# Expert 0 gate/up matmuls finished bank by bank, with the vector clamps started per bank and the PE hook schedule adjusted

A Trainium2 kernel in raw Bass, reviewed for correctness before it was run.

## The reference

~~~python
import math
import jax, jax.numpy as jnp
from jax import lax
import numpy as np
D_MODEL = 1024
BATCH = 1
SEQ = 256
DEPTH = 1
N_META = 16
CONV_W = D_MODEL // 2
CONV_GROUPS = 8
LRU_W = D_MODEL // 2
LRU_HEADS = 8
D_MIX = CONV_W + LRU_W
D_IN = 2 * CONV_W + 2 * LRU_W
CONV_K = 31
LRU_CONV_K = 4
RG_C = 8.0
N_EXPERTS = 32
TOP_K = 4
D_EXPERT = D_MODEL
SWIGLU_ALPHA = 1.702
SWIGLU_LIMIT = 7.0
NORM_EPS = 1e-6
LN_EPS = 1e-5
kernel_name = "hymba_conformer_rglru_moe_block"
def rms_norm(x, g):
    x32 = x.astype(jnp.float32)
    y = x32 * lax.rsqrt(jnp.mean(x32 * x32, axis=-1, keepdims=True) + NORM_EPS)
    return (y * g.astype(jnp.float32)).astype(x.dtype)
def layer_norm(x, g, b):
    x32 = x.astype(jnp.float32)
    mu = jnp.mean(x32, axis=-1, keepdims=True)
    xc = x32 - mu
    y = xc * lax.rsqrt(jnp.mean(xc * xc, axis=-1, keepdims=True) + LN_EPS)
    return (y * g.astype(jnp.float32) + b.astype(jnp.float32)).astype(x.dtype)
def causal_depthwise_conv(x, w, b):
    k = w.shape[0]
    xp = jnp.pad(x, ((0, 0), (k - 1, 0), (0, 0)))
    y = lax.conv_general_dilated(
        xp, w[:, None, :].astype(x.dtype), window_strides=(1,), padding="VALID",
        dimension_numbers=("NWC", "WIO", "NWC"), feature_group_count=x.shape[-1])
    return y + b.astype(x.dtype)
def conformer_conv_group(val, gate, dw_w, dw_b, ln_g, ln_b):
    u = val * jax.nn.sigmoid(gate)
    u = causal_depthwise_conv(u, dw_w, dw_b)
    u = layer_norm(u, ln_g, ln_b)
    return jax.nn.silu(u)
def _lru_combine(left, right):
    a1, b1 = left
    a2, b2 = right
    return a1 * a2, a2 * b1 + b2
def rg_lru(x, w_a, b_a, w_x, b_x, lam):
    bsz, t, c = x.shape
    xh = x.reshape(bsz, t, LRU_HEADS, c // LRU_HEADS)
    r = jax.nn.sigmoid(jnp.einsum("bthi,hij->bthj", xh, w_a).reshape(bsz, t, c) + b_a)
    i = jax.nn.sigmoid(jnp.einsum("bthi,hij->bthj", xh, w_x).reshape(bsz, t, c) + b_x)
    r32 = r.astype(jnp.float32)
    log_a = -RG_C * r32 * jax.nn.softplus(-lam.astype(jnp.float32))
    a = jnp.exp(log_a)
    mult = jnp.sqrt(-jnp.expm1(2.0 * log_a))
    is_start = (jnp.arange(t) == 0)[None, :, None]
    mult = jnp.where(is_start, 1.0, mult)
    bterm = mult * (i.astype(jnp.float32) * x.astype(jnp.float32))
    _, h = lax.associative_scan(_lru_combine, (a, bterm), axis=1)
    return h.astype(x.dtype)
def griffin_group(xin, gin, conv_w, conv_b, w_a, b_a, w_x, b_x, lam):
    y = jax.nn.gelu(gin, approximate=True)
    u = causal_depthwise_conv(xin, conv_w, conv_b)
    u = rg_lru(u, w_a, b_a, w_x, b_x, lam)
    return u * y
def moe_ffn(u, w_router, b_router, w_gu, b_gu, w_down, b_down):
    bsz, t, d = u.shape
    tok = u.reshape(bsz * t, d)
    logits = (tok @ w_router + b_router).astype(jnp.float32)
    vals, idx = lax.top_k(logits, TOP_K)
    wts = jax.nn.softmax(vals, axis=-1)
    gates = jnp.einsum("nk,nke->ne", wts, jax.nn.one_hot(idx, N_EXPERTS, dtype=jnp.float32))
    gates = gates.astype(tok.dtype)
    def expert_step(acc, xs):
        wgu, bgu, wd, bd, g = xs
        hgu = tok @ wgu + bgu
        x_glu = jnp.minimum(hgu[:, 0::2], SWIGLU_LIMIT)
        x_lin = jnp.clip(hgu[:, 1::2], -SWIGLU_LIMIT, SWIGLU_LIMIT)
        act = x_glu * jax.nn.sigmoid(SWIGLU_ALPHA * x_glu) * (x_lin + 1.0)
        out = act @ wd + bd
        return acc + g[:, None] * out, None
    acc, _ = lax.scan(expert_step, jnp.zeros_like(tok), (w_gu, b_gu, w_down, b_down, gates.T))
    return acc.reshape(bsz, t, d)
def setup_inputs(seed: int = 0) -> dict:
    key = jax.random.key(seed)
    ks = jax.random.split(key, 24)
    f32 = jnp.float32
    L = DEPTH
    nrm = lambda k, shape, fan_in: jax.random.normal(k, shape, f32) * (fan_in ** -0.5)
    small = lambda k, shape, s=0.02: jax.random.normal(k, shape, f32) * s
    blk = LRU_W // LRU_HEADS
    u = jax.random.uniform(ks[14], (L, LRU_W), f32, 0.9, 0.999)
    a0 = u ** (1.0 / RG_C)
    lam = jnp.log(a0) - jnp.log1p(-a0)
    return {
        "x": jax.random.normal(ks[0], (BATCH, SEQ, D_MODEL), f32),
        "meta_tokens": jax.random.normal(ks[1], (N_META, D_MODEL), f32),
        "g_mix": 1.0 + small(ks[2], (L, D_MODEL)),
        "w_in": nrm(ks[3], (L, D_MODEL, D_IN), D_MODEL),
        "conv_dw_w": nrm(ks[4], (L, CONV_K, CONV_W), CONV_K),
        "conv_dw_b": small(ks[5], (L, CONV_W)),
        "conv_ln_g": 1.0 + small(ks[6], (L, CONV_W)),
        "conv_ln_b": small(ks[7], (L, CONV_W)),
        "lru_conv_w": nrm(ks[8], (L, LRU_CONV_K, LRU_W), LRU_CONV_K),
        "lru_conv_b": small(ks[9], (L, LRU_W)),
        "lru_wa": nrm(ks[10], (L, LRU_HEADS, blk, blk), blk),
        "lru_ba": small(ks[11], (L, LRU_W)),
        "lru_wx": nrm(ks[12], (L, LRU_HEADS, blk, blk), blk),
        "lru_bx": small(ks[13], (L, LRU_W)),
        "lru_lambda": lam,
        "w_out": nrm(ks[15], (L, D_MIX, D_MODEL), D_MIX),
        "g_ffn": 1.0 + small(ks[16], (L, D_MODEL)),
        "w_router": nrm(ks[17], (L, D_MODEL, N_EXPERTS), D_MODEL),
        "b_router": small(ks[18], (L, N_EXPERTS), 0.01),
        "w_gate_up": nrm(ks[19], (L, N_EXPERTS, D_MODEL, 2 * D_EXPERT), D_MODEL),
        "b_gate_up": small(ks[20], (L, N_EXPERTS, 2 * D_EXPERT)),
        "w_down": nrm(ks[21], (L, N_EXPERTS, D_EXPERT, D_MODEL), D_EXPERT),
        "b_down": small(ks[22], (L, N_EXPERTS, D_MODEL)),
        "g_final": 1.0 + small(ks[23], (D_MODEL,)),
    }
def reference(x, meta_tokens, g_mix, w_in, conv_dw_w, conv_dw_b, conv_ln_g, conv_ln_b,
              lru_conv_w, lru_conv_b, lru_wa, lru_ba, lru_wx, lru_bx, lru_lambda, w_out,
              g_ffn, w_router, b_router, w_gate_up, b_gate_up, w_down, b_down, g_final):
    bsz = x.shape[0]
    meta = jnp.broadcast_to(meta_tokens[None].astype(x.dtype), (bsz, N_META, D_MODEL))
    h = jnp.concatenate([meta, x], axis=1)
    for l in range(DEPTH):
        u = rms_norm(h, g_mix[l])
        z = u @ w_in[l]
        c_val, c_gate, r_x, r_gate = jnp.split(
            z, [CONV_W, 2 * CONV_W, 2 * CONV_W + LRU_W], axis=-1)
        conv_out = conformer_conv_group(c_val, c_gate, conv_dw_w[l], conv_dw_b[l],
                                        conv_ln_g[l], conv_ln_b[l])
        lru_out = griffin_group(r_x, r_gate, lru_conv_w[l], lru_conv_b[l], lru_wa[l], lru_ba[l],
                                lru_wx[l], lru_bx[l], lru_lambda[l])
        mix = jnp.concatenate([conv_out, lru_out], axis=-1)
        h = h + mix @ w_out[l]
        u = rms_norm(h, g_ffn[l])
        h = h + moe_ffn(u, w_router[l], b_router[l], w_gate_up[l], b_gate_up[l],
                        w_down[l], b_down[l])
    h = rms_norm(h, g_final)
    return h[:, N_META:]
_drawn_inputs = setup_inputs
def setup_inputs(seed=0):
    import zlib
    import numpy as np
    out = dict(_drawn_inputs(seed))
    spreads = {}
    factors = {'lru_ba': 14.985, 'lru_bx': 10.75, 'b_gate_up': 5.563, 'b_down': 6.398, 'g_final': 8.45}
    for name, (base, spread) in spreads.items():
        noise = np.random.default_rng([zlib.crc32(name.encode()), seed]).standard_normal(out[name].shape)
        drawn = base * np.exp(spread * noise) if base else spread * noise
        out[name] = __import__('jax').numpy.asarray(drawn.astype(out[name].dtype))
    for name, factor in factors.items():
        out[name] = (out[name] * factor).astype(out[name].dtype)
    return out
~~~

## The kernel before

This version passed the check below.

Parts that the change does not touch are left out, as marked.

~~~python
import concourse.bass as bass
from concourse import mybir
from concourse.alu_op_type import AluOpType as ALU
from contextlib import ExitStack
import numpy as np
f32 = mybir.dt.float32
bf16 = mybir.dt.bfloat16
i32 = mybir.dt.int32
ACT = mybir.ActivationFunctionType
AX = mybir.AxisListType
P = 128
D = 1024
KD = D // P
META = 16
SEQ = 256
T = META + SEQ
TT = SEQ // P
CW = 512
CC = CW // P
TAPS = 31
POOL_TAPS = (9, 10, 10, 11)
PROD = 4
LTAPS = 4
NE = 32
TOPK = 4
F2 = 2 * D
SLOTS = 64
EXTRA = SEQ // SLOTS - 1
CAND = EXTRA * NE
XCOLS = 16
ITEMS = NE + XCOLS
TURN = 10
LIST = 2
FINE = 6
SP_EXP, SP_DONE = 3, 24
NEG_EPS, LN_EPS = 1e-6, 1e-5
V_CW, V_CB, V_LG, V_LB, V_LW, V_LCB, V_BA, V_BX = 0, 31, 32, 33, 34, 38, 39, 40
NV = 41
NG = 2 * KD
GP = 4
PK = KD // GP
C_ID, C_TRI, C_SLOT = 0, P, 2 * P
C_TRI96 = 3 * P
C_RR = C_TRI96 + CAND
C_THRB = C_RR + P
C_SEL = C_THRB + P
C_IOTA = C_SEL + NE + 1
C_EID = C_IOTA + XCOLS
C_THRC = C_EID + 1
C_COLS = C_THRC + 1
# ... lines 51 to 66 left out
def build(nc, x, meta, g_mix, w_in, cdw, cdb, clg, clb, lcw, lcb, lwa, lba, lwx, lbx, lam,
          w_out, g_ffn, w_router, b_router, w_gu, b_gu, w_dn, b_dn, g_final, const, out):
    ctx = ExitStack()
    with ctx:
        def sb(name, cols, dt=f32):
            return ctx.enter_context(nc.sbuf_tensor(name, [P, cols], dt))
        def sem(name):
            return ctx.enter_context(nc.semaphore(name))
        gu_ring = ctx.enter_context(nc.sbuf_tensor("gu_ring", [P, 2, KD, F2], f32))
        dn_odd = ctx.enter_context(nc.sbuf_tensor("dn_odd", [P, KD // 2, D], f32))
        dn_ring = ctx.enter_context(nc.sbuf_tensor("dn_ring", [P, KD, D], f32))
        xh = ctx.enter_context(nc.sbuf_tensor("xh", [P, TT, D], f32))
# ... lines 79 to 87 left out
        wr = ctx.enter_context(nc.sbuf_tensor("wr", [P, KD, NE], f32))
# ... lines 89 to 194 left out
        gfin_rows = tails[NE:NE + 2, :]
        outb = gu_ring[:, 1, 2, :].rearrange("p (t d) -> p t d", t=TT)
        sqb = gu_ring[:, 1, 3, :].rearrange("p (t d) -> p t d", t=TT)
        pair = [ctx.enter_context(nc.psum_tensor(f"bank{i}", [P, 1024], f32)) for i in range(2)]
        bank = [pair[i // 2][:, 512 * (i % 2):512 * (i % 2) + 512] for i in range(4)]
        bank += [ctx.enter_context(nc.psum_tensor(f"bank{i}", [P, 512], f32)) for i in range(4, 8)]
        accb = [[bank[0], bank[1]], [bank[2], bank[3]]]
        gub = [bank[4], bank[5]]
        tb, db = bank[6], bank[7]
        lgn = bank[5][:, 0:2 * (NE + 1)].rearrange("p (t e) -> p t e", t=TT)
        def tap_sum(c, i):
            return bank[4 + c][:, SEQ * i:SEQ * (i + 1)]
        def first_part(i):
            return (db if i % 2 else tb)[:, P * (i // 2):P * (i // 2 + 1)]
        def hacc(d):
            return bank[d % 4][:, SEQ * (d // 4):SEQ * (d // 4 + 1)]
# ... lines 211 to 223 left out
        tail_q = [sem("tail_q0"), sem("tail_q1")]
        gu_used = [sem("gu_used0"), sem("gu_used1")]
        row_in, row_used = [sem(f"row_in{j}") for j in range(GP)], sem("row_used")
        last_in = [sem("last_in0"), sem("last_in1")]
        dn_used = sem("dn_used")
        wout_used = sem("wout_used")
        dv = sem("dve_step")
        bd_zero, wr_ok = sem("bd_zero"), sem("wr_ok")
        set_ok, g_ps, g_ok, vecT, vec_ok = sem("set_ok"), sem("g_ps"), sem("g_ok"), sem("vecT"), sem("vec_ok")
        sq0_ok, ms_ok, rt_ok, dg_ok, rb_ps = sem("sq0_ok"), sem("ms_ok"), sem("rt_ok"), sem("dg_ok"), sem("rb_ps")
        xT_ps, xT_dve, xT_act, uT_ok = sem("xT_ps"), sem("xT_dve"), sem("xT_act"), sem("uT_ok")
        zg_ps, z_ps, zg_act, z_dve, zx_act, zr_act = (sem(n) for n in ("zg_ps", "z_ps", "zg_act", "z_dve", "zx_act", "zr_act"))
        tap_act, rx_zero = sem("tap_act"), sem("rx_zero")
        prod_act, sum_pool = sem("prod_act"), sem("sum_pool")
        sp_act, sp_pool = sem("sp_act"), sem("sp_pool")
        lu_ok, lg_ps, lg_act, lr_act, la_act = sem("lu_ok"), sem("lg_ps"), sem("lg_act"), sem("lr_act"), sem("la_act")
        sq_ok, rinv_ok = sem("sq_ok"), sem("rinv_ok")
        yc_ok, mean_ps, xc_ok, sq2_ok, var_ps = (sem(n) for n in ("yc_ok", "mean_ps", "xc_ok", "sq2_ok", "var_ps"))
        lns_ok, yn_ok = sem("lns_ok"), sem("yn_ok")
        mixc_ok, mixl_ok, h_ps, h_ok = sem("mixc_ok"), sem("mixl_ok"), sem("h_ps"), sem("h_ok")
        hsq_ok, lgp_ps, lgT_ok, lgn_ps = sem("hsq_ok"), sem("lgp_ps"), sem("lgT_ok"), sem("lgn_ps")
        rt2_ok, rinv2_ok, back_ps, xn_ok = sem("rt2_ok"), sem("rinv2_ok"), sem("back_ps"), sem("xn_ok")
        ex_in, ex_ok, mask_ok, pos_ps = sem("ex_in"), sem("ex_ok"), sem("mask_ok"), sem("pos_ps")
        x_dve, x_pe, fx_ok, q_ok = sem("x_dve"), sem("x_pe"), sem("fx_ok"), sem("q_ok")
        oh_ok, gath_ps, xg_ok = sem("oh_ok"), sem("gath_ps"), sem("xg_ok")
        xgc_ok, xgT_ps = sem("xgc_ok"), sem("xgT_ps")
        first_ps, first_ok, sqs_ok = sem("first_ps"), sem("first_ok"), sem("sqs_ok")
        glu_ok, gu_read, sg_ok, act_ok = sem("glu_ok"), sem("gu_read"), sem("sg_ok"), sem("act_ok")
        gT_ps, gT_ok, aT_ps, aT_ok = sem("gT_ps"), sem("gT_ok"), sem("aT_ps"), sem("aT_ok")
        y_ps, y_ok = sem("y_ps"), sem("y_ok")
        tail_in, gfin_in, fin_dve, fin_sq, fin_ev, bd_ps, ms3_ok, rt3_ok, inv3_ok, out_ok, out_act, out_done = (
            sem(n) for n in ("tail_in", "gfin_in", "fin_dve", "fin_sq", "fin_ev", "bd_ps", "ms3_ok", "rt3_ok", "inv3_ok",
                             "out_ok", "out_act", "out_done"))
        w_in_v = w_in[0].rearrange("(k p) (b c n) -> p k b c n", p=P, b=4, c=CC)
        w_out_v = w_out[0].rearrange("(k p) n -> p k n", p=P)
        gu_v = w_gu[0].rearrange("e (p k) n -> e p (k n)", p=P)
        dn_v = w_dn[0].rearrange("e (h p k) n -> e h p (k n)", h=2, p=P)
        def gu_slot(s, j):
            return gu_ring[:, s, PK * j:PK * (j + 1), :].rearrange("p k n -> p (k n)")
        def gu_rows(e, j):
            return gu_v[e, :, PK * F2 * j:PK * F2 * (j + 1)]
        def gu_half(s, j):
            return gu_ring[:, s, 4 * j:4 * j + 4, :].rearrange("p k n -> p (k n)")
        def gu_half_rows(e, j):
            return gu_v[e, :, 4 * F2 * j:4 * F2 * (j + 1)]
        def half_row(a, b):
            return a.rearrange("p (h b n) -> p h b n", h=2, b=2)[:, :, b, :]
        def dn_head(e):
            return dn_v[e, 0]
        def head_slot(odd):
            return (dn_odd[:, :, :] if odd else dn_ring[:, 0:4, :]).rearrange("p k n -> p (k n)")
        def head_part(odd, a, b):
            return (dn_odd if odd else dn_ring)[:, a:b, :].rearrange("p k n -> p (k n)")
        def head_rows(e, a, b):
            return dn_v[e, 0, :, D * a:D * b]
# ... lines 279 to 288 left out
        def _(sp):
# ... lines 290 to 292 left out
            for p in range(KD):
                piece = gu_ring[:, 0, p, :].rearrange("p (k b n) -> p k b n", k=KD, b=2)
                for b in (1, 0):
                    sp.dma_start(piece[:, :, b, :], w_in_v[:, :, 2 * (p // CC) + b, p % CC, :]).then_inc(win_in[p][b], 16)
# ... lines 297 to 317 left out
            def gu_quarters(s, e, free):
                for j in range(GP):
                    sp.wait_ge(gu_used[s], free[j])
                    sp.dma_start(gu_slot(s, j), gu_rows(e, j)).then_inc(gu_in[s][j], 16)
            def gu_single_rows(e):
                for j in range(GP):
                    k = PK * j
                    if j == 0:
                        for b in range(2):
                            sp.wait_ge(row_used, b + 1)
                            sp.dma_start(half_row(gu_ring[:, 1, 0, :], b), half_row(gu_v[e, :, 0:F2], b)).then_inc(row_in[0], 16)
                    else:
                        sp.wait_ge(row_used, j + 2)
                        sp.dma_start(gu_ring[:, 1, k, :], gu_v[e, :, F2 * k:F2 * (k + 1)]).then_inc(row_in[j], 16)
                    sp.wait_ge(gu_used[1], j + 1)
                    sp.dma_start(gu_ring[:, 1, k + 1, :], gu_v[e, :, F2 * (k + 1):F2 * (k + 2)]).then_inc(gu_in[1][j], 16)
            def gu_part(s, e, done, j):
                sp.wait_ge(gu_used[s], done * 2 + (j + 5))
                sp.dma_start(gu_half(s, j), gu_half_rows(e, j)).then_inc(guh_in[s][j], 16)
            def gu_load(s, e, done):
# ... lines 338 to 342 left out
            def tail_quarter(e, j, done):
                if j:
                    sp.wait_ge(y_ps, done + 1)
                else:
                    sp.wait_ge(dn_used, done * 2 + 2)
                sp.dma_start(quarter_slot(j), quarter_rows(e, j)).then_inc(tail_q[j], 16)
# ... lines 349 to 462 left out
        def _(pool):
            G = nc.gpsimd
# ... lines 465 to 477 left out
            for c in range(CC):
                pool.wait_ge(tap_act, 3 * c - 1 if c else 1)
                for i in range(POOL_TAPS[c]):
                    pool.wait_ge(prod_act, n + 1)
# ... lines 482 to 510 left out
        def _(act):
# ... lines 512 to 539 left out
            def gate_sigmoid(c):
# ... lines 541 to 543 left out
                else:
                    act.wait_ge(sq0_ok, 4)
                nc.scalar.activation(sig, bank[2 * (c % 2) + 1][:, 0:T] if c else gate0, ACT.Sigmoid).then_inc(zg_act, 1)
            def first_tap(c, k, out):
                src = gpad[:, c, META + k:META + k + SEQ]
# ... lines 549 to 633 left out
            def gather_copy(n):
                act.wait_ge(gath_ps, n)
                nc.scalar.activation(xgn, tb[:, :], ACT.Copy).then_inc(xgc_ok, 1)
            def expert(n):
                act.wait_ge(glu_ok, n + 1)
                nc.scalar.activation(sigm, xglu, ACT.Sigmoid, scale=1.702).then_inc(sg_ok, 1)
                gather_copy(n + 1)
                act.wait_ge(gT_ps, n + 1)
                nc.scalar.activation(gT, gub[1][:, 0:SEQ], ACT.Copy).then_inc(gT_ok, 1)
                act.wait_ge(aT_ps, n + 1)
                nc.scalar.activation(actT, gub[0][:, :], ACT.Copy).then_inc(aT_ok, 1)
                act.wait_ge(y_ps, n + 1)
                nc.scalar.activation(yv, db[:, :], ACT.Copy).then_inc(y_ok, 1)
# ... lines 647 to 649 left out
            def sigmoid(n):
                act.wait_ge(glu_ok, n + 1)
                nc.scalar.activation(sigm, xglu, ACT.Sigmoid, scale=1.702).then_inc(sg_ok, 1)
            def gates_copy(n):
                act.wait_ge(gT_ps, n + 1)
                nc.scalar.activation(gT, gub[1][:, 0:SEQ], ACT.Copy).then_inc(gT_ok, 1)
            def act_copy(n):
                act.wait_ge(aT_ps, n + 1)
                nc.scalar.activation(actT, gub[0][:, :], ACT.Copy).then_inc(aT_ok, 1)
            sigmoid(NE - 2)
            gather_copy(NE - 1)
# ... lines 661 to 663 left out
            act.wait_ge(aT_ps, NE)
            nc.scalar.activation(last_actT, gub[0][:, :], ACT.Copy).then_inc(aT_ok, 1)
            act.wait_ge(y_ps, NE - 1)
            nc.scalar.activation(yv, db[:, :], ACT.Copy).then_inc(y_ok, 1)
# ... lines 668 to 692 left out
        def _(v):
# ... lines 694 to 702 left out
            V = nc.vector
# ... lines 704 to 761 left out
            last = [0, 0]
            def taps(c, first, count):
                for k in range(first, first + count):
                    v.wait_ge(dv, last[k % 2])
                    a = tap_sum(c, k % 2)
                    last[k % 2] = mark(V.scalar_tensor_tensor(a, gpad[:, c, META + k:META + k + SEQ], col(V_CW + k, c), a, ALU.mult, ALU.add))
            def merge(c):
# ... lines 769 to 772 left out
                if c:
                    V.tensor_tensor(lnr, yc[:, 0, :] if c == 1 else lnr, yc[:, c, :], ALU.add).then_inc(yc_ok, 1)
                    v.wait_ge(yc_ok, c)
            glu(0)
# ... lines 777 to 827 left out
            for c in range(1, CC):
                v.wait_ge(sq2_ok, c + 1)
                V.tensor_tensor(lnr, lnsq[:, 0, :] if c == 1 else lnr, lnsq[:, c, :], ALU.add).then_inc(sqs_ok, 1)
                v.wait_ge(sqs_ok, c)
            lru_conv(1)
# ... lines 833 to 868 left out
            for t in range(TT):
                link(V.max(mx[:, t, :], lg[:, t, :]))
            v4 = mx[:, :, TOPK - 1:TOPK]
            V.tensor_tensor(mask0, lg[:, :, 0:1], v4, ALU.is_ge).then_inc(mask_ok, 1)
# ... lines 873 to 889 left out
            def gathered(n):
                v.wait_ge(xgT_ps, n + 1)
                V.tensor_tensor(xgT[:, :, :], tb[:, :].rearrange("p (k s) -> p k s", k=KD),
                                gffn[:, :].unsqueeze(2).to_broadcast([P, KD, SLOTS]), ALU.mult).then_inc(xg_ok, 1)
            def first_gathered(i):
                k = 2 * i
                return V.tensor_tensor(xgT[:, k:k + 2, :], first_part(i).rearrange("p (k s) -> p k s", k=2),
                                       gffn[:, k:k + 2].unsqueeze(2).to_broadcast([P, 2, SLOTS]), ALU.mult)
            for i in range(3):
                v.wait_ge(first_ps, i + 1)
                first_gathered(i).then_inc(first_ok, 1)
                if i == 0:
                    chosen()
            v.wait_ge(pos_ps, 2)
            v.wait_ge(mask_ok, 2)
            link(filled(NE, mask[:, :, :]))
            v.wait_ge(xgT_ps, 1)
            first_gathered(3).then_inc(xg_ok, 1)
            v.wait_ge(ex_ok, TT)
            link(V.tensor_tensor(ex[:, :, :], ex[:, :, :], mask[:, :, :], ALU.mult))
            link(V.tensor_reduce(den[:, :, 0], ex[:, :, :], axis=AX.X, op=ALU.add))
            link(V.reciprocal(den[:, :, :], den[:, :, :]))
            link(V.tensor_tensor(gatet[:, :, 0:NE], ex[:, :, :], den[:, :, 0:1].to_broadcast([P, TT, NE]), ALU.mult))
            def over_64():
                v.wait_ge(x_pe, 1)
                V.tensor_scalar(fx[c9, 0:1], db[c9, 0:1], cst[c9, C_THRC:C_THRC + 1], None, ALU.is_gt).then_inc(x_dve, 1)
            def list_places():
                v.wait_ge(x_pe, 2)
                V.tensor_copy(fx[c9, 1:2], db[c9, 1:2]).then_inc(fx_ok, 1)
                v.wait_ge(fx_ok, 1)
                V.tensor_scalar(sel96, cst[c9, C_IOTA:C_IOTA + XCOLS], fx[c9, 1:2], fx[c9, 0:1], ALU.is_equal, ALU.mult).then_inc(x_dve, 1)
            base = step[0]
            def expert(n, s, freed, between=None, more=True):
                if more:
                    one_hot(n + 1)
                for t in range(TT):
                    ins = V.tensor_scalar(wonehot[:, t, :], slot_no, post[:, t, bass.ds(n, 1)], gatet[:, t, bass.ds(n, 1)], ALU.is_equal, ALU.mult)
                ins.then_inc(oh_ok, 1)
                if between:
                    between()
                v.wait_ge(gu_used[s], freed)
                def half(a, b):
                    return a.rearrange("p (k q) -> p k q", k=4)[:, :, 64 * b:64 * b + 64]
                for b in range(2):
                    glu_v = gub[b][:, :].rearrange("p (q k two) -> p two k q", k=4, two=2)
                    ins = V.tensor_scalar(half(xglu, b), glu_v[:, 0], 7.0, None, ALU.min)
                ins.then_inc(glu_ok, 1)
                for b in range(2):
                    glu_v = gub[b][:, :].rearrange("p (q k two) -> p two k q", k=4, two=2)
                    ins = V.tensor_scalar(half(lin, b), glu_v[:, 1], 7.0, -7.0, ALU.min, ALU.max)
                ins.then_inc(gu_read, 1)
                v.wait_ge(gu_read, n + 1)
                v.wait_ge(glu_ok, n + 1)
                V.scalar_tensor_tensor(lin, lin, 1.0, xglu, ALU.add, ALU.mult).then_inc(dv, 1)
                v.wait_ge(dv, n + (base + 1))
                v.wait_ge(sg_ok, n + 1)
                V.tensor_tensor(actv, lin, sigm, ALU.mult).then_inc(act_ok, 1)
                if more:
                    select(n + 1)
                    gathered(n + 1)
            def freed_after(g):
                return g * 2 + 6
            def two_experts(g, **first):
                expert(g * 2, 1, freed_after(g), **first)
                expert(g * 2 + 1, 0, freed_after(g))
            expert(0, 1, 4, between=over_64)
            expert(1, 0, 4)
            with v.Fori(1, LIST) as g:
                two_experts(g)
            def list_copies():
                v.wait_ge(x_pe, 3)
                V.tensor_copy(postT, tb[0:NE, 0:SEQ])
                V.tensor_copy(gateT[64:128, :], tb[64:128, SEQ:2 * SEQ])
                V.tensor_copy(sel32, db[0:NE, 0:XCOLS])
                V.tensor_copy(sel32b, db[top32, 0:XCOLS])
                V.tensor_copy(selt[:, NE:], db[:, XCOLS:2 * XCOLS])
                V.tensor_copy(qi[0:1, :], db[0:1, 2 * XCOLS:3 * XCOLS + 1]).then_inc(x_dve, 1)
            def table_copies():
                v.wait_ge(x_pe, 4)
                for table, src in ((post, db), (gatet, tb)):
                    ins = V.tensor_copy(table[:, :, NE:], src[:, 0:TT * XCOLS].rearrange("p (t q) -> p t q", t=TT))
                ins.then_inc(q_ok, 1)
            def gain_copies():
                v.wait_ge(x_pe, 5)
                V.tensor_copy(gfin[:, 0:512], db[:, :])
                V.tensor_copy(gfin[:, 512:1024], tb[:, :]).then_inc(x_dve, 1)
            expert(LIST * 2, 1, freed_after(LIST), between=list_places)
            expert(LIST * 2 + 1, 0, freed_after(LIST), between=list_copies)
            expert(LIST * 2 + 2, 1, freed_after(LIST + 1), between=table_copies)
            expert(LIST * 2 + 3, 0, freed_after(LIST + 1), between=gain_copies)
            v.wait_ge(q_ok, 1)
            with v.Fori(LIST + 2, NE // 2 - 1) as g:
                two_experts(g)
            expert(NE - 2, 1, freed_after(NE // 2 - 1))
            expert(NE - 1, 0, freed_after(NE // 2 - 1), more=False)
            v.wait_ge(y_ps, NE)
            V.tensor_copy(yv, tb[:, :]).then_inc(y_ok, 1)
            v.wait_ge(q_ok, 1)
            n_x = v.value_load(qi[0:1, XCOLS:XCOLS + 1], min_val=0, max_val=XCOLS - 1)
            with v.If(n_x > 0):
# ... lines 990 to 992 left out
                with v.Fori(0, n_x) as q:
                    expert(q + NE, 0, q * 2 + freed_after(NE // 2))
            v.wait_ge(x_dve, 4)
            def gained(t, b):
# ... lines 997 to 1013 left out
        def _(pe):
# ... lines 1015 to 1024 left out
            for t in range(TT):
# ... lines 1026 to 1030 left out
                for k in range(KD):
                    if t == 0 and k == KD - 1:
                        pe.wait_ge(g_ok, 1)
                    ins = nc.tensor.transpose(bank[k][:, META + t * P:META + (t + 1) * P], xh[:, t, k * P:(k + 1) * P], ident)
                    if t == TT - 1:
                        ins.then_inc(xT_ps, 1)
            def spread_rstd():
# ... lines 1038 to 1040 left out
                for t in range(TT):
                    ins = mm(bank[3][:, META + t * P:META + (t + 1) * P], ones[:, :], dg[:, t, :], start=False, stop=True, skip_group_check=True)
                ins.then_inc(rb_ps, 1)
            def z_half(p, b):
                pe.wait_ge(win_in[p][b], 16)
                first = b
                if 2 <= p < CC + 2:
                    if b:
                        pe.wait_ge(zg_act, p - 1)
                    else:
                        pe.wait_ge(z_dve, p - 1)
                if p >= CC + 2:
                    if b:
                        pe.wait_ge(zr_act, p - CC - 1)
                    else:
                        pe.wait_ge(zx_act, p - CC - 1)
                w = gu_ring[:, 0, p, :].rearrange("p (k b n) -> p k b n", k=KD, b=2)
# ... lines 1058 to 1154 left out
            def places(n, m):
                mm(bank[6][:, 0:n], tri_b[:, :], m[:, 0, 0:n], start=True, stop=True)
                mm(bank[6][:, n:2 * n], ones_b[:, :], m[:, 0, 0:n], start=False, stop=False, skip_group_check=True)
                mm(bank[6][:, n:2 * n], tri_b[:, :], m[:, 1, 0:n], start=False, stop=True, skip_group_check=True).then_inc(pos_ps, 1)
            def bias(n):
                pe.wait_ge(selb_ok, n + 1)
                for b in range(2):
                    for h in range(2):
                        r = slice(32 * (2 * b + h), 32 * (2 * b + h) + NE)
                        mm(gub[b][64 * h:64 * h + 64, :], selb[r, :], bgu[r, :], start=True, stop=False)
            def gather(n, after):
                pe.wait_ge(oh_ok, after)
# ... lines 1167 to 1171 left out
            def turn_gathered(n):
# ... lines 1173 to 1175 left out
                ins.then_inc(xgT_ps, 1)
            def first_gather(i, halves=range(2)):
                for h in halves:
                    for t in range(TT):
                        ins = mm(first_part(i)[:, SLOTS * h:SLOTS * (h + 1)], xn[:, t, 512 * h + P * i:512 * h + P * (i + 1)],
                                 onehot[:, t, :], start=(h == 0 and t == 0), stop=True, skip_group_check=True)
                return ins
            def second_part():
                first_gather(1, (1,)).then_inc(first_ps, 1)
            def third_part():
                pe.wait_ge(xn_ok, 8)
                first_gather(2).then_inc(first_ps, 1)
            def fourth_part():
                pe.wait_ge(mask_ok, 2)
                places(NE, mask)
                first_gather(3).then_inc(xgT_ps, 1)
            def counts():
                for b in range(EXTRA):
                    for t in range(TT):
# ... lines 1195 to 1197 left out
            pe.wait_ge(mask_ok, 1)
            pe.wait_ge(tri_ok, 2)
            places(1, mask0)
            bias(0)
            pe.wait_ge(xn_ok, 4)
            pe.wait_ge(oh_ok, 1)
            first_gather(0).then_inc(first_ps, 1)
            first_gather(1, (0,))
            c9 = slice(0, CAND)
            def combine(n, last=False, tiles=range(TT)):
                pe.wait_ge(y_ok, n + 1)
                for t in tiles:
                    for h in range(2):
                        ins = mm(accb[t][h][:, :], gT[64 * h:64 * h + 64, t * P:(t + 1) * P], yv[64 * h:64 * h + 64, :],
                                 start=False, stop=True, skip_group_check=True)
                        if last:
                            ins.then_inc(bd_ps, 1)
            def gate_up(n, s, loads, before, hooks=(), halves=False, freed=4, rows_out=False, rows_in=False):
                if before is not None:
                    pe.wait_ge(gT_ok, n)
                    pe.wait_ge(aT_ok, n)
                    bias(n)
                if before is not None:
                    pe.wait_ge(xg_ok, n + 1)
                for j in range(KD):
                    if before is None and j in (0, 2, 4):
                        pe.wait_ge(first_ok, j // 2 + 1)
                    if before is None and j == 6:
                        pe.wait_ge(xg_ok, 1)
                    if halves and j % 4 == 0:
                        pe.wait_ge(guh_in[s][j // 4], loads * 16)
                    if rows_in and j % PK == 0:
                        pe.wait_ge(row_in[j // PK], 16 if j else 32)
                    if not halves and j % PK == (PK - 1 if rows_in else 0):
                        pe.wait_ge(gu_in[s][j // PK], loads * 16)
                    for b in range(2):
                        for h in range(2):
                            ins = mm(gub[b][64 * h:64 * h + 64, :], xgT[:, j, :],
                                     gu_ring[:, s, j, 1024 * h + 512 * b:1024 * h + 512 * b + 512],
                                     start=False, stop=(j == KD - 1))
                        if rows_out and j == 0 and b == 0:
                            ins.then_inc(row_used, 1)
                    if j % freed == freed - 1:
                        ins.then_inc(gu_used[s], 1)
                    elif rows_out:
                        ins.then_inc(row_used, 1)
                    if j in hooks:
                        hooks[j]()
            def gates_turned(n):
                pe.wait_ge(gu_read, n + 1)
                for t in range(TT):
                    ins = nc.tensor.transpose(gub[1][:, t * P:(t + 1) * P], wonehot[:, t, :], ident)
                ins.then_inc(gT_ps, 1)
            def act_turned(n):
                pe.wait_ge(act_ok, n + 1)
                for c in range(4):
                    ins = nc.tensor.transpose(gub[0][:, c * P:(c + 1) * P], actv[:, c * P:(c + 1) * P], ident)
                ins.then_inc(aT_ps, 1)
            def down(n, odd, heads, tails, quarters=False, last=False, moved=False, first=False, begun=False, split=None, hooks=(), a=actT, out=db):
                pe.wait_ge(aT_ok, n + 1)
                for k in range(KD):
                    if split:
                        if k in split:
                            pe.wait_ge(split[k], (48 if split[k] is row_in[0] else 32) if split[k] in row_in else heads * 16)
                    elif begun and k < 2:
                        pe.wait_ge(last_in[0], 32)
                    elif k == (2 if begun else 0):
                        pe.wait_ge(head_in[odd], heads * 16)
                    if last and k >= 6:
                        pe.wait_ge(last_in[k - 6], 16 if k - 6 else 48)
                    elif quarters and k in (4, 6):
                        pe.wait_ge(tail_q[k // 2 - 2], (2 if k == 4 and n == 0 else tails) * 16)
                    if not quarters and k == 4:
                        pe.wait_ge(half_in, tails * 16)
                    w = dn_1[:, k - 4, :] if moved and k in (4, 5) else (dn_odd if odd and k < 4 else dn_ring)[:, k, :]
                    at = (k % 4) * P + (k // 4) * SLOTS
                    for h in range(2):
                        ins = mm(out[64 * h:64 * h + 64, :], a[:, at:at + SLOTS], w[:, 512 * h:512 * h + 512],
                                 start=(k == 0), stop=(k == KD - 1))
                    if k in (3, 5):
                        ins.then_inc(dn_used, 1)
                    if first and k < 2:
                        ins.then_inc(row_used, 1)
                    if k in hooks:
                        hooks[k]()
                ins.then_inc(y_ps, 1)
            def expert_up(n, s, loads, before, hooks=(), before_turn=None, before_down=None, tiles=range(TT), **pieces):
                gate_up(n, s, loads, before, hooks, **pieces)
                if before_turn:
                    before_turn()
                gather(n + 1, n * 2 + 3)
                if before is not None:
                    combine(before, tiles=tiles)
                gates_turned(n)
                act_turned(n)
                turn_gathered(n + 1)
                if before_down:
                    before_down()
            def expert(n, s, loads, before, heads, tails, quarters=False, down_with=None, **extra):
                expert_up(n, s, loads, before, **extra)
                down(n, 1 - s, heads, tails, quarters, **(down_with or {}))
            def list_places():
                pe.wait_ge(x_dve, 1)
# ... lines 1301 to 1304 left out
            def add_b_down():
                pe.wait_ge(tail_in, 32)
                for t in range(TT):
                    for b in range(2):
                        r = slice(64 + 32 * b, 96 + 32 * b)
                        mm(accb[t][b][:, :], gateT[r, t * P:(t + 1) * P], tails[r, :],
                           start=False, stop=True, skip_group_check=True)
            def list_counts():
                pe.wait_ge(x_dve, 2)
# ... lines 1314 to 1321 left out
                mm(db[0:1, 2 * XCOLS:3 * XCOLS], cst[c9, C_EID:C_EID + 1], sel96, start=True, stop=True)
                mm(db[0:1, 3 * XCOLS:3 * XCOLS + 1], fx[c9, 0:1], ones[c9, 0:1], start=True, stop=True).then_inc(x_pe, 1)
            def list_tables():
                pe.wait_ge(y_ok, LIST * 2 + 2)
                for t in range(TT):
                    ts = slice(t * XCOLS, (t + 1) * XCOLS)
                    mm(db[:, ts], postT[:, t * P:(t + 1) * P], sel32, start=True, stop=False)
                    mm(db[:, ts], cst[c9, C_THRB:C_THRB + P], sel96, start=False, stop=True)
                    ins = mm(tb[:, ts], gateT[top32, t * P:(t + 1) * P], sel32b, start=True, stop=True)
                ins.then_inc(x_pe, 1)
                add_b_down()
            def wait_tables():
                pe.wait_ge(q_ok, 1)
            def gain_rows():
                pe.wait_ge(gfin_in, 16)
                pe.wait_ge(y_ok, LIST * 2 + 3)
                for b, out in ((0, db), (1, tb)):
                    ins = mm(out[:, :], ident[NE:NE + 2, NE + b:NE + b + 1].to_broadcast([2, P]), gfin_rows, start=True, stop=True)
                ins.then_inc(x_pe, 1)
            def wait_gain():
                pe.wait_ge(x_dve, 4)
            def two_experts(g, first=None, then=None):
                expert(g * 2, 1, g - 2, g * 2 - 1, g + 1, g * 2 - 5, halves=True, **(first or {}))
                expert(g * 2 + 1, 0, g - 2, g * 2, g + 1, g * 2 - 4, halves=True, **(then or {}))
            expert(0, 1, 1, None, 1, 1, quarters=True, freed=PK, rows_out=True, down_with=dict(first=True), hooks={0: second_part, 2: third_part, 4: fourth_part, 6: counts})
            expert(1, 0, 1, 0, 1, 2, quarters=True, freed=PK, down_with=dict(moved=True))
            expert(2, 1, 2, 1, 2, 3, quarters=True, freed=PK, rows_in=True, down_with=dict(begun=True))
            expert(3, 0, 2, 2, 2, 4, quarters=True, freed=PK)
            mid = KD // 2
            expert(4, 1, 3, 3, 3, 5, quarters=True, hooks={mid: list_places})
            expert(5, 0, 3, 4, 3, 6, quarters=True, hooks={mid: list_counts}, before_turn=wait_list)
            two_experts(LIST + 1, dict(hooks={mid: list_tables}, before_turn=wait_tables),
                        dict(hooks={mid: gain_rows}, before_turn=wait_gain))
            with pe.Fori(LIST + 2, NE // 2 - 2) as g:
                two_experts(g)
            def combine_29():
                combine(NE - 3, tiles=(0,))
            def turn_31():
                act_turned(NE - 1)
            def combine_30():
                combine(NE - 2)
                pe.wait_ge(oh_ok, 2 * NE)
                gates_turned(NE - 1)
            expert(NE - 4, 1, 4, NE - 5, NE // 2 - 1, NE - 3 - FINE)
            expert(NE - 3, 0, 4, NE - 4, NE // 2 - 1, NE - 2 - FINE)
            expert_up(NE - 2, 1, 5, NE - 3, hooks={5: combine_29}, tiles=(1,))
            gate_up(NE - 1, 0, 5, NE - 2)
            down(NE - 2, 0, NE // 2, FINE + 1, quarters=True, split={0: row_in[0], 2: head_in[0]}, hooks={5: turn_31})
            down(NE - 1, 1, NE // 2, FINE + 2, quarters=True, last=True,
                 split={0: row_in[1], 1: row_in[2], 2: head_in[1]}, hooks={1: combine_30}, a=last_actT, out=tb)
            n_x = pe.value_load(qi[0:1, XCOLS:XCOLS + 1], min_val=0, max_val=XCOLS - 1)
            with pe.If(n_x > 0):
                gather(NE, 2 * NE + 1)
                turn_gathered(NE)
                with pe.Fori(0, n_x) as q:
                    expert_up(q + NE, 0, q + (NE // 2 - 4), q + (NE - 1), halves=True)
                    down(q + NE, 0, q + (NE // 2 + 1), q + (NE - 2 - FINE + 1))
                    pe.wait_ge(y_ok, q + (NE + 1))
            pe.wait_ge(gT_ok, NE)
            combine(NE - 1, last=True)
def kernel(**inputs):
# ... lines 1383 to 1385 left out
    from concourse.bass_utils import run_bass_kernel_spmd as _run
    nc = _bacc.Bacc("TRN2", target_bir_lowering=False, num_devices=1, dynamic_dma_scratch_size=1024)
    names = ["x", "meta_tokens", "g_mix", "w_in", "conv_dw_w", "conv_dw_b", "conv_ln_g", "conv_ln_b",
             "lru_conv_w", "lru_conv_b", "lru_wa", "lru_ba", "lru_wx", "lru_bx", "lru_lambda", "w_out",
             "g_ffn", "w_router", "b_router", "w_gate_up", "b_gate_up", "w_down", "b_down", "g_final"]
    arrays, args = {}, []
    for name in names + ["shape_constants"]:
        a = constants() if name == "shape_constants" else _np.ascontiguousarray(inputs[name])
        arrays[f"in_{name}"] = a
        args.append(nc.dram_tensor(f"in_{name}", a.shape, _mybir.dt.from_np(a.dtype), kind="ExternalInput").ap())
    out = nc.dram_tensor("out_0", (1, SEQ, D), _mybir.dt.float32, kind="ExternalOutput").ap()
# ... lines 1397 to 1400 left out
~~~

## The change

For the first expert, the last four gate/up steps run as rows 6 and 7 for bank 0, then rows 6 and 7 for bank 1. Bank 0 is therefore complete while TensorE still streams into bank 1. A new semaphore, `bank0_ps`, lets VectorE clamp the gate and linear halves of bank 0 during that time, and the existing `gu_used` wait covers bank 1. The overflow `counts` matmuls move from hook 6 to hook 5, so that `over_64` on VectorE does not hold up the early clamps. All other experts keep the old order.

~~~diff
--- before.py
+++ after.py
@@ -250,8 +250,9 @@
         first_ps, first_ok, sqs_ok = sem("first_ps"), sem("first_ok"), sem("sqs_ok")
         glu_ok, gu_read, sg_ok, act_ok = sem("glu_ok"), sem("gu_read"), sem("sg_ok"), sem("act_ok")
         gT_ps, gT_ok, aT_ps, aT_ok = sem("gT_ps"), sem("gT_ok"), sem("aT_ps"), sem("aT_ok")
         y_ps, y_ok = sem("y_ps"), sem("y_ok")
+        bank0_ps = sem("bank0_ps")
         tail_in, gfin_in, fin_dve, fin_sq, fin_ev, bd_ps, ms3_ok, rt3_ok, inv3_ok, out_ok, out_act, out_done = (
             sem(n) for n in ("tail_in", "gfin_in", "fin_dve", "fin_sq", "fin_ev", "bd_ps", "ms3_ok", "rt3_ok", "inv3_ok",
                              "out_ok", "out_act", "out_done"))
         w_in_v = w_in[0].rearrange("(k p) (b c n) -> p k b c n", p=P, b=4, c=CC)
@@ -918,27 +919,37 @@
                 V.tensor_copy(fx[c9, 1:2], db[c9, 1:2]).then_inc(fx_ok, 1)
                 v.wait_ge(fx_ok, 1)
                 V.tensor_scalar(sel96, cst[c9, C_IOTA:C_IOTA + XCOLS], fx[c9, 1:2], fx[c9, 0:1], ALU.is_equal, ALU.mult).then_inc(x_dve, 1)
             base = step[0]
-            def expert(n, s, freed, between=None, more=True):
+            def expert(n, s, freed, between=None, more=True, by_banks=False):
                 if more:
                     one_hot(n + 1)
                 for t in range(TT):
                     ins = V.tensor_scalar(wonehot[:, t, :], slot_no, post[:, t, bass.ds(n, 1)], gatet[:, t, bass.ds(n, 1)], ALU.is_equal, ALU.mult)
                 ins.then_inc(oh_ok, 1)
                 if between:
                     between()
-                v.wait_ge(gu_used[s], freed)
                 def half(a, b):
                     return a.rearrange("p (k q) -> p k q", k=4)[:, :, 64 * b:64 * b + 64]
-                for b in range(2):
+                def gate(b):
                     glu_v = gub[b][:, :].rearrange("p (q k two) -> p two k q", k=4, two=2)
-                    ins = V.tensor_scalar(half(xglu, b), glu_v[:, 0], 7.0, None, ALU.min)
-                ins.then_inc(glu_ok, 1)
-                for b in range(2):
+                    return V.tensor_scalar(half(xglu, b), glu_v[:, 0], 7.0, None, ALU.min)
+                def linear(b):
                     glu_v = gub[b][:, :].rearrange("p (q k two) -> p two k q", k=4, two=2)
-                    ins = V.tensor_scalar(half(lin, b), glu_v[:, 1], 7.0, -7.0, ALU.min, ALU.max)
-                ins.then_inc(gu_read, 1)
+                    return V.tensor_scalar(half(lin, b), glu_v[:, 1], 7.0, -7.0, ALU.min, ALU.max)
+                if by_banks:
+                    v.wait_ge(bank0_ps, 1)
+                    gate(0)
+                    linear(0)
+                    v.wait_ge(gu_used[s], freed)
+                    gate(1).then_inc(glu_ok, 1)
+                    linear(1).then_inc(gu_read, 1)
+                else:
+                    v.wait_ge(gu_used[s], freed)
+                    gate(0)
+                    gate(1).then_inc(glu_ok, 1)
+                    linear(0)
+                    linear(1).then_inc(gu_read, 1)
                 v.wait_ge(gu_read, n + 1)
                 v.wait_ge(glu_ok, n + 1)
                 V.scalar_tensor_tensor(lin, lin, 1.0, xglu, ALU.add, ALU.mult).then_inc(dv, 1)
                 v.wait_ge(dv, n + (base + 1))
@@ -951,9 +962,9 @@
                 return g * 2 + 6
             def two_experts(g, **first):
                 expert(g * 2, 1, freed_after(g), **first)
                 expert(g * 2 + 1, 0, freed_after(g))
-            expert(0, 1, 4, between=over_64)
+            expert(0, 1, 4, between=over_64, by_banks=True)
             expert(1, 0, 4)
             with v.Fori(1, LIST) as g:
                 two_experts(g)
             def list_copies():
@@ -1218,26 +1229,32 @@
                     pe.wait_ge(aT_ok, n)
                     bias(n)
                 if before is not None:
                     pe.wait_ge(xg_ok, n + 1)
-                for j in range(KD):
-                    if before is None and j in (0, 2, 4):
+                steps = [(j, b) for j in range(KD) for b in range(2)]
+                if before is None:
+                    steps[2 * KD - 4:] = [(KD - 2, 0), (KD - 1, 0), (KD - 2, 1), (KD - 1, 1)]
+                for j, b in steps:
+                    if b == 0 and before is None and j in (0, 2, 4):
                         pe.wait_ge(first_ok, j // 2 + 1)
-                    if before is None and j == 6:
+                    if b == 0 and before is None and j == 6:
                         pe.wait_ge(xg_ok, 1)
-                    if halves and j % 4 == 0:
+                    if b == 0 and halves and j % 4 == 0:
                         pe.wait_ge(guh_in[s][j // 4], loads * 16)
-                    if rows_in and j % PK == 0:
+                    if b == 0 and rows_in and j % PK == 0:
                         pe.wait_ge(row_in[j // PK], 16 if j else 32)
-                    if not halves and j % PK == (PK - 1 if rows_in else 0):
+                    if b == 0 and not halves and j % PK == (PK - 1 if rows_in else 0):
                         pe.wait_ge(gu_in[s][j // PK], loads * 16)
-                    for b in range(2):
-                        for h in range(2):
-                            ins = mm(gub[b][64 * h:64 * h + 64, :], xgT[:, j, :],
-                                     gu_ring[:, s, j, 1024 * h + 512 * b:1024 * h + 512 * b + 512],
-                                     start=False, stop=(j == KD - 1))
-                        if rows_out and j == 0 and b == 0:
+                    for h in range(2):
+                        ins = mm(gub[b][64 * h:64 * h + 64, :], xgT[:, j, :],
+                                 gu_ring[:, s, j, 1024 * h + 512 * b:1024 * h + 512 * b + 512],
+                                 start=False, stop=(j == KD - 1))
+                    if b == 0:
+                        if rows_out and j == 0:
                             ins.then_inc(row_used, 1)
+                        if before is None and j == KD - 1:
+                            ins.then_inc(bank0_ps, 1)
+                        continue
                     if j % freed == freed - 1:
                         ins.then_inc(gu_used[s], 1)
                     elif rows_out:
                         ins.then_inc(row_used, 1)
@@ -1342,9 +1359,9 @@
                 pe.wait_ge(x_dve, 4)
             def two_experts(g, first=None, then=None):
                 expert(g * 2, 1, g - 2, g * 2 - 1, g + 1, g * 2 - 5, halves=True, **(first or {}))
                 expert(g * 2 + 1, 0, g - 2, g * 2, g + 1, g * 2 - 4, halves=True, **(then or {}))
-            expert(0, 1, 1, None, 1, 1, quarters=True, freed=PK, rows_out=True, down_with=dict(first=True), hooks={0: second_part, 2: third_part, 4: fourth_part, 6: counts})
+            expert(0, 1, 1, None, 1, 1, quarters=True, freed=PK, rows_out=True, down_with=dict(first=True), hooks={0: second_part, 2: third_part, 4: fourth_part, 5: counts})
             expert(1, 0, 1, 0, 1, 2, quarters=True, freed=PK, down_with=dict(moved=True))
             expert(2, 1, 2, 1, 2, 3, quarters=True, freed=PK, rows_in=True, down_with=dict(begun=True))
             expert(3, 0, 2, 2, 2, 4, quarters=True, freed=PK)
             mid = KD // 2
~~~

## The check

The check is the build for the chip, then a run in the instruction-level simulator with its race detector on. The run must end, and the outputs must be finite and agree with the reference within bounds. The ways it can end:

A. it passes
B. a data race: two accesses to the same memory (SBUF, PSUM or DRAM) that nothing orders, a PSUM bank conflict among them
C. a semaphore race: a wait that different increments can meet, or an increment or clear that is not ordered with a wait and can change what the wait sees
D. deadlock or hang: instructions wait on each other for ever, whether the build finds the cycle, the simulator stops, or the run times out
E. NaN or inf turns up in an output or on the way
F. wrong values: finite, but they differ from the reference by more than the check allows
G. a read of memory that was never written or still holds another tile's data, or an access out of bounds
H. the build refuses the kernel: no space, an operand or instruction that the hardware rules do not allow, or a check of the builder such as low-precision accumulation
I. the chip stops the program with an error

## The review, before the run

**PSUM bank 7 (`db`), the moved `counts` hook: least trusted.**
- `first_part(3)` is `db[:, 128:256]`. PE writes it in `fourth_part` (hook 4) and signals with `first_gather(3).then_inc(xgT_ps, 1)`.
- VectorE reads it in `first_gathered(3).then_inc(xg_ok, 1)`, after `filled(NE, mask[:, :, :])` and `v.wait_ge(xgT_ps, 1)`.
- `counts` must write `db[0:96, 0:1]`, because `over_64` reads `db[c9, 0:1]` after `x_pe` reaches 1. That is the same 2 KiB bank, in quadrants 0 to 2 of the partitions VectorE is reading.
- Before the change, `counts` ran after step 6, and step 6 began with `pe.wait_ge(xg_ok, 1)`. That wait put the VectorE read ahead of the write.
- Now PE runs hook 4, then (5,0) and (5,1), then `counts`, and only then reaches the `xg_ok` wait at (6,0).
- The last VectorE progress PE has seen is `first_ok >= 3` at j=4 and `mask_ok >= 2` in `fourth_part`. Both precede `first_gathered(3)`.
- Step 5 adds no wait in expert 0: with `PK` = 2, the `gu_in` wait falls on even j.
- The three hidden lines begin inside the double loop of `counts`, which makes a wait there unlikely.
- Only four 512-column matmuls separate the signal from the new write. That is a delay, not an order.
- The bytes are disjoint, but the Trainium skill's PSUM page says a TensorE write and a VectorE read collide per bank and quadrant, even at disjoint columns.
- The surrounding code guards by bank: `fourth_part` writes `tb` only after `first_ok` 3, and `third_part` only after `first_ok` 1.

**Early clamps on `gub[0]`: safe.** `bank0_ps` rises on the last (7,0) matmul, and in-order PE has then finished every bank 4 write. The remaining steps (6,1) and (7,1) write bank 5. The next write to bank 4 is `act_turned`, behind `act_ok`. `gates_turned` overwrites bank 5 behind `gu_read`, which now rises on `linear(1)`, the last read.

**`gu_used[1]`: safe.** With `freed=PK` it rises at j = 1, 3, 5, 7 on b=1, which makes 4 and meets `v.wait_ge(gu_used[s], freed)` with `freed` = 4. Rows 6 and 7 are both fully read by (7,1).

**`row_used`: safe.** Increments come at (0,0), (0,1), (2,1), (4,1), (6,1), which makes 5. The loader waits for 1, 2, 3, 4, 5. Row 6 is released at (6,1), after both of its halves were read.

**`bank0_ps`: safe.** One increment under `before is None`, one wait under `by_banks=True`; neither is in a loop.

**Weight and activation arrival: safe.** (6,0) carries both the `gu_in[1][3]` and `xg_ok` waits, ahead of (7,0), (6,1) and (7,1).

**Other experts: safe.** The flattened step list keeps the j, b order and all waits at b=0. `continue` keeps hooks and releases at b=1. The VectorE `else` branch issues the same four clamps with the same signals.

**Deadlock: none found.** `counts` needs the mask, already waited for. VectorE's `x_pe` wait is met earlier than before. PE's later `xg_ok` wait is met by VectorE work that precedes `over_64`.

**Numerics: safe.** Each bank still sums j = 0 to 7 onto its bias. A `start` in `counts` clears only written-bits in `db`, and `first_gather(3)` is already complete on PE.

**Build: low risk.** One semaphore is added; operand shapes are unchanged.

The open place is the `db` bank, where no semaphore replaces `xg_ok`. It would pass only if the check ignores unordered accesses to disjoint columns of one bank, or judges by simulated overlap and the read happens to finish first.

A 0.17, B 0.75, C 0.02, D 0.02, E 0.01, F 0.01, G 0.01, H 0.01, I 0.00

Forecast: B.

## The result

The version failed with a data race.

~~~text
PsumBankConflict: PSUM bank conflict (core 0): DVE READ(bank7) and the earlier PE WRITE(bank7) both use PSUM bank 7, partitions 0-31, and nothing orders them: the earlier instruction is PE instruction #329 and engine DVE is only synchronized with PE instructions through #323. Two engines may not access one 2048-byte PSUM bank within the same 32-partition quadrant at the same time, reads included and whether or not their bytes overlap (here partitions 0-31 on PE and 0-127 on DVE): the bank is one single-ported RAM per partition and the hardware does not arbitrate. On trn2 the NEFF runs to completion and NRT reports TRAINIUM_NC_ERROR_TYPE_PSUM_COLLISION (NRT_EXEC_COMPLETED_WITH_ERR, code 1004), a colliding read can return corrupted data and a colliding Activation or DVE write is mostly dropped; measured for every pairing of a PE write, an Activation read or write and a DVE read or write in one block, clean across quadrants and across banks. Order the two with a semaphore wait, or put them on different banks. (neuron-cc's scheduler fences such pairs, in a pass concourse does not run; Tile serializes the accesses to each PSUM bank.)
Prior Instruction I-2406 :  PE Matmult out=[dt.float32@bank7_set:[[512, 32], [1, 1]]] in=[dt.bfloat16@ones_b_set:[[128, 128], [1, 1]], dt.bfloat16@reg4_set+716:[[5520, 128], [1, 32]]] start_tensor_calc=False stop_tensor_calc=True tile_size=(128, 32) tile_position=(0, 0) 
Current Instruction I-1521 : DVE TensorTensor wait:S[xgT_ps]>=1 out=[dt.float32@reg3_set+384:[[2176, 128], [1, 128]]] in=[dt.float32@bank7_set+128:[[512, 128], [1, 128]], dt.float32@gffn_set+6:[[8, 128], [1, 2], [0, 64]]] op=AluOpType.mult  update:S[xg_ok]++1
~~~

## The repair

A later version passed the same check. Against the failing version:

~~~diff
--- before.py
+++ after.py
@@ -1247,24 +1247,26 @@
                     for h in range(2):
                         ins = mm(gub[b][64 * h:64 * h + 64, :], xgT[:, j, :],
                                  gu_ring[:, s, j, 1024 * h + 512 * b:1024 * h + 512 * b + 512],
                                  start=False, stop=(j == KD - 1))
                     if b == 0:
                         if rows_out and j == 0:
                             ins.then_inc(row_used, 1)
                         if before is None and j == KD - 1:
                             ins.then_inc(bank0_ps, 1)
+                        if before is None and j == KD - 2:
+                            hooks[j]()
                         continue
                     if j % freed == freed - 1:
                         ins.then_inc(gu_used[s], 1)
                     elif rows_out:
                         ins.then_inc(row_used, 1)
-                    if j in hooks:
+                    if j in hooks and not (before is None and j == KD - 2):
                         hooks[j]()
             def gates_turned(n):
                 pe.wait_ge(gu_read, n + 1)
                 for t in range(TT):
                     ins = nc.tensor.transpose(gub[1][:, t * P:(t + 1) * P], wonehot[:, t, :], ident)
                 ins.then_inc(gT_ps, 1)
             def act_turned(n):
                 pe.wait_ge(act_ok, n + 1)
                 for c in range(4):
@@ -1354,19 +1356,19 @@
                 pe.wait_ge(y_ok, LIST * 2 + 3)
                 for b, out in ((0, db), (1, tb)):
                     ins = mm(out[:, :], ident[NE:NE + 2, NE + b:NE + b + 1].to_broadcast([2, P]), gfin_rows, start=True, stop=True)
                 ins.then_inc(x_pe, 1)
             def wait_gain():
                 pe.wait_ge(x_dve, 4)
             def two_experts(g, first=None, then=None):
                 expert(g * 2, 1, g - 2, g * 2 - 1, g + 1, g * 2 - 5, halves=True, **(first or {}))
                 expert(g * 2 + 1, 0, g - 2, g * 2, g + 1, g * 2 - 4, halves=True, **(then or {}))
-            expert(0, 1, 1, None, 1, 1, quarters=True, freed=PK, rows_out=True, down_with=dict(first=True), hooks={0: second_part, 2: third_part, 4: fourth_part, 5: counts})
+            expert(0, 1, 1, None, 1, 1, quarters=True, freed=PK, rows_out=True, down_with=dict(first=True), hooks={0: second_part, 2: third_part, 4: fourth_part, 6: counts})
             expert(1, 0, 1, 0, 1, 2, quarters=True, freed=PK, down_with=dict(moved=True))
             expert(2, 1, 2, 1, 2, 3, quarters=True, freed=PK, rows_in=True, down_with=dict(begun=True))
             expert(3, 0, 2, 2, 2, 4, quarters=True, freed=PK)
             mid = KD // 2
             expert(4, 1, 3, 3, 3, 5, quarters=True, hooks={mid: list_places})
             expert(5, 0, 3, 4, 3, 6, quarters=True, hooks={mid: list_counts}, before_turn=wait_list)
             two_experts(LIST + 1, dict(hooks={mid: list_tables}, before_turn=wait_tables),
                         dict(hooks={mid: gain_rows}, before_turn=wait_gain))
             with pe.Fori(LIST + 2, NE // 2 - 2) as g:
~~~

## Which parts matter

Each of these was run through the same check:

- only the part of the repair at lines 1261 to 1261 (from `if j in hooks:`) of the failing version: failed with a data race, as before
- only the part of the repair at lines 1363 to 1363 (from `expert(0, 1, 1, None, 1, 1, quarters=True, freed=PK, rows_out=True, do`) of the failing version: passed the check

## Why

**The fault.** The call for expert 0 moved `counts` from hook 6 to hook 5:

`hooks={0: second_part, 2: third_part, 4: fourth_part, 5: counts}`

On PE, the wait that protects bank 7 is `pe.wait_ge(xg_ok, 1)`. It runs at `j == 6` with `b == 0`. Before the change, hook 6 ran after that wait. At hook 5, `counts` runs before it.

**Order of events.**
- At hook 4, `fourth_part` writes `first_part(3)`, which is `db[:, 128:256]`. It signals with `first_gather(3).then_inc(xgT_ps, 1)`.
- PE then issues (5,0) and (5,1), two matmuls each. Expert 0 meets no wait at j = 5, because `PK` is 2 and its `gu_in` waits fall on even j.
- Hook 5 then writes bank 7 through `counts`.
- VectorE meanwhile passes `v.wait_ge(xgT_ps, 1)` and reads bank 7 in `first_gathered(3).then_inc(xg_ok, 1)`.

The tool's second instruction is that read. It waits on `xgT_ps`, takes `bank7_set+128` and `gffn_set+6`, and updates `xg_ok`. The earlier instruction is a PE write to one column of bank 7 on partitions 0-31.

The numbers fit: DVE is synchronized through PE #323, and the write is #329. If #323 is the signalling matmul and each matmul counts once, the four matmuls of j = 5 are #324 to #327. Then #329 is the second matmul of `counts`. Its `start_tensor_calc=False` agrees with a second tile accumulating in the first block. The body of `counts` is left out, so this is a fit and not a proof.

The wait on `xgT_ps` orders the read only after #323. PE has not waited on `xg_ok`, so nothing orders the `counts` write against the read. The bytes differ (column 0 against columns 128 to 255), but the bank and quadrant are the same.

**The repair.** The run of line 1363 alone decides it: putting back `6: counts` passed. With the new step list, hook 6 then fires after (6,1). That is after the `xg_ok` wait at (6,0). This is a real cure: the read completes before `xg_ok` rises, and `counts` writes bank 7 after PE has seen it.

The altered line 1261 alone failed as before. It only suppresses a hook at j = 6, and the failing version has no hook there.

The added `hooks[j]()` at `b == 0` puts `counts` between (6,0) and (7,0), still behind the wait. With line 1363 alone, `counts` comes after (7,0). VectorE runs `over_64`, which waits for `x_pe`, before it waits for `bank0_ps`. The clamps of bank 0 would therefore start later. So this line and line 1261 concern placement and not the race. The added line on its own was not run; by the code it would look up a missing key 6.

**Not part of the fault.** With line 1363 alone, the reordered last four steps, `bank0_ps` and the split clamps stayed as they were, and the check passed.

**Not settled.** No timing was shown. The exact trip of `counts` behind #329 rests on the count above.

## On a chip

It could do harm: the Trainium skill's PSUM page reports that a TensorE write and a VectorE read meeting in one bank and quadrant raise a collision error (status 1004) and can corrupt the read, even at disjoint columns. Here the read feeds `xgT`, the input of expert 0's gate/up matmuls. Whether the two accesses would really overlap in time on a chip was not shown.

## The review in hindsight

The review was right, in both the letter and the place. The deciding step was asking which wait had ordered the old position: "Before the change, `counts` ran after step 6, and step 6 began with `pe.wait_ge(xg_ok, 1)`." It then listed what PE had seen of VectorE at hook 5 and found only signals that precede `first_gathered(3)`.

Three further steps held up. It inferred the bank and quadrants of the left-out `counts` from the read in `over_64`. It checked that j = 5 adds no wait, since `PK` is 2. It treated disjoint columns of one bank as a conflict, which the tool message states in so many words. "Only four 512-column matmuls separate the signal from the new write" fits the gap between #323 and #329, if the instructions count as set out above and #328 is the first matmul of `counts`.

Its clearance of the reordered steps and of `bank0_ps` agrees with the run of line 1363 alone, which kept them and passed.

## What to carry to other kernels

When a block of instructions is moved earlier on its engine, list the waits it used to sit behind and ask which of them protected something it reads or writes. A wait placed for one operand, here `xg_ok` for `xgT`, may also be the only guard of a PSUM bank. Check PSUM by bank and 32-partition quadrant and not by columns, and do not take a few matmuls in between for an order.
